# A change to a kernel

A Trainium2 kernel in Tile. Each change is traced through the code before it is run; then its result is given, and at the end why.

## The inputs

From the reference program:

~~~python
D_MODEL = 1024
BATCH = 1
SEQ = 256
DEPTH = 2
HEAD_DIM = 64
A_HEADS = 8
B_HEADS = 4
C_HEADS = 4
A_WIDTH = A_HEADS * HEAD_DIM
B_WIDTH = B_HEADS * HEAD_DIM
C_WIDTH = C_HEADS * HEAD_DIM
MIX_WIDTH = A_WIDTH + B_WIDTH + C_WIDTH
MOBA_BLOCK = 256
MOBA_TOPK = 3
MOBA_QCHUNK = 128
RET_CHUNK = 256
MLSTM_CHUNK = 128
PAD_MULT = 256
CONV_K = 4
RMS_EPS = 1e-6
HEAD_NORM_EPS = 1e-5
ROPE_BASE = 10000.0
SPLIT_SIZES = [A_WIDTH] * 4 + [B_WIDTH] * 4 + [C_WIDTH] * 5 + [C_HEADS, C_HEADS]
N_IN = sum(SPLIT_SIZES)
DEPTH_2 = 1
GRID_W = 64
D_MIX = D_MODEL
N_Q_HEADS = 8
N_KV_HEADS = 2
GQA_GROUP = N_Q_HEADS // N_KV_HEADS
ATTN_W = N_Q_HEADS * HEAD_DIM
KV_W = N_KV_HEADS * HEAD_DIM
LRU_W = D_MIX - ATTN_W
LRU_BLOCKS = 8
LRU_BW = LRU_W // LRU_BLOCKS
LRU_C = 8.0
CONV_W = 4
CONV_PAD_L = 2
ROPE_THETA = 10000.0
ROPE_HALF = HEAD_DIM // 2
Q_BLOCK = 128
N_EXPERTS = 32
TOP_K = 4
D_FF = D_MODEL
SWIGLU_ALPHA = 1.702
SWIGLU_LIMIT = 7.0
MOE_BLOCK = 256
NORM_EPS = 1e-5
def setup_inputs(seed=0):
    out = dict(first_inputs(seed))
    for name, value in second_inputs(seed + 1).items():
        if name != "x":
            out[name + "_2"] = value
    return out
def setup_inputs(seed=0):
    import zlib
    import numpy as np
    out = dict(_drawn_inputs(seed))
    spreads = {}
    factors = {'b_gate_2': 8.0, 'b_up_2': 24.172, 'b_down_2': 8.0}
    for name, (base, spread) in spreads.items():
        noise = np.random.default_rng([zlib.crc32(name.encode()), seed]).standard_normal(out[name].shape)
        drawn = base * np.exp(spread * noise) if base else spread * noise
        out[name] = __import__('jax').numpy.asarray(drawn.astype(out[name].dtype))
    for name, factor in factors.items():
        out[name] = (out[name] * factor).astype(out[name].dtype)
    return out
~~~

## The kernel

This version passes the check below. Parts that the changes do not touch are left out, as marked.

~~~python
from collections import deque
from contextlib import ExitStack
import numpy as np
import concourse.bass as bass
import concourse.tile as tile
from concourse import mybir
F32 = mybir.dt.float32
F32R = mybir.dt.float32r
I32 = mybir.dt.int32
AF = mybir.ActivationFunctionType
OP = mybir.AluOpType
AX = mybir.AxisListType
NEG = -1e30
CAP = 64
LOOK = 3
def _cols(v):
    return np.asarray(v).reshape(-1, 128).T
def _col_layout():
    at, off = {}, 0
# ... lines 20 to 22 left out
    ):
        at[name] = (off, n)
        off += n
    return at, off
# ... lines 27 to 31 left out
def _constants():
# ... lines 33 to 35 left out
    def add(name, a):
        a = np.asarray(a, f).reshape(128, -1)
        CST[name] = (sum(b.shape[1] for b in parts), a.shape[1])
        parts.append(a)
    add("ident", np.eye(128))
# ... lines 41 to 54 left out
    th = (f(1) / (f(10000.0) ** np.linspace(0, 1, 32, dtype=f))).astype(f)
    ang = pos[:, :, None] * th
# ... lines 57 to 60 left out
    add("ccos", np.concatenate([np.cos(a) for a in rc for _ in range(2)], axis=2))
# ... lines 62 to 64 left out
    add("owner", np.where(p[:, None] // 32 == p[None, :] // 32, p[:, None] % 32, -1))
    return np.ascontiguousarray(np.concatenate(parts, axis=1), dtype=f)
# ... lines 67 to 69 left out
SEC2 = [("q", 0, 512), ("kv", 512, 256), ("lx", 768, 512), ("lg", 1280, 512)]
SPLIT2 = "AV VV AV VG AV AG AG AG VG AG VG VV AG AG VG VG VG VG VV AV AG AG VV VV".split()
def _prep(i):
    a = {k: np.asarray(v) for k, v in i.items()}
    z = {}
    def tiles(w, c, n):
        return np.ascontiguousarray(w[:, c:c + n].reshape(2, 4, 128, n).transpose(0, 2, 1, 3).reshape(2, 128, 4 * n))
    for l in range(2):
        for name, c, n in SEC1:
            z[f"w{l}_{name}"] = tiles(a["w_in"][l], c, n)
        for h in range(2):
            z[f"w{l}_o{h}"] = tiles(a["w_out"][l], 512 * h, 512)
    w2 = a["w_in_2"][0]
    heads = np.concatenate([np.arange(64) + 64 * h for h in (0, 4, 1, 5, 2, 6, 3, 7)])
    for name, c, n in SEC2:
        z[f"w2_{name}"] = tiles(w2[:, heads] if name == "q" else w2, c, n)
    for h in range(2):
        z[f"w2_o{h}"] = tiles(a["w_out_2"][0], 512 * h, 512)
    for name in ("w_gate_2", "w_up_2", "w_down_2"):
        w = a[name][0].reshape(32, 4, 2, 128, 1024).transpose(0, 1, 3, 2, 4)
        z[name] = np.ascontiguousarray(w).reshape(32, 4, 128, 2048)
    z["w_router"] = a["w_router_2"][0].reshape(8, 128, 32).transpose(1, 0, 2).reshape(128, 256)
    bd = np.zeros((128, 2, 2, 4, 128), np.float32)
    for g, name in enumerate(("lru_wa_2", "lru_wi_2")):
        w = a[name][0]
        for h in range(2):
            bd[64 * h:64 * h + 64, :, g, :, 64 * h:64 * h + 64] = w[:, h::2].transpose(2, 0, 1, 3)
# ... lines 97 to 103 stand in the diff
        c[:, COLS[name][0] + off:COLS[name][0] + off + v.shape[1]] = v
    for l in range(2):
        put(f"norm{l}", a["norm_w"][l])
        put(f"y{l}", a["ret_norm_w"][l])
        put(f"y{l}", a["mlstm_norm_w"][l], 2)
        put(f"cw{l}", a["conv_w"][l])
        put(f"cb{l}", a["conv_b"][l])
    put("n1g", a["norm1_g_2"][0])
    put("final", a["final_norm_w"])
    put("cw2", a["conv_w_2"][0])
    put("cb2", a["conv_b_2"][0])
    put("ba", a["lru_ba_2"][0])
    put("bi", a["lru_bi_2"][0])
    put("lam", a["lru_lam_2"][0])
    put("og", a["attn_out_g_2"][0])
    put("og", a["lru_out_g_2"][0], 4)
    put("n2g", a["norm2_g_2"][0])
    put("slotp", np.arange(128) % 64)
    z["cols"] = c
    z["rows"] = np.concatenate([a["final_norm_w"], a["final_g_2"], a["gate_bias"][0], a["gate_bias"][1],
                                a["q_norm_g_2"][0], a["k_norm_g_2"][0], a["b_router_2"][0]])[None, :]
    z["x"] = np.ascontiguousarray(a["x"].reshape(2, 128, 1024).transpose(1, 0, 2))
    z["const"] = CONST
    return {k: np.ascontiguousarray(v) for k, v in z.items()}
class _Chains:
    def __init__(self):
        self.now, self.chains = 0, []
    def add(self, *steps, after=None):
        if after is not None and after in self.chains:
            after[0].extend(steps)
# ... lines 134 to 154 left out
def _build(tc, T, out):
    nc = tc.nc
    V, S, G, PE = nc.vector, nc.scalar, nc.gpsimd, nc.tensor
    ctx = ExitStack()
    keep = ctx.enter_context(tc.tile_pool(name="keep", bufs=1))
    small = ctx.enter_context(tc.tile_pool(name="small", bufs=2))
    big = ctx.enter_context(tc.tile_pool(name="big", bufs=1))
# ... lines 162 to 164 left out
    def sections(prefix, secs, pairs):
        for n, _, c in secs:
            for h in range(2):
                seq.extend([(len(order), 0), (len(order), 1)])
                order.append((f"{prefix}_{n}", h, c))
        at = {}
        for p in pairs:
            h = p // 4
            for c in range(2):
                if (c, h) not in at:
                    at[c, h] = len(order)
                    order.append((f"{prefix}_o{c}", h, 512))
                seq.append((at[c, h], p % 4 // 2))
# ... lines 178 to 185 left out
    def give(*slots):
        free.extend(slots)
        while free and nxt[0] < len(order):
# ... lines 189 to 192 left out
            for o in range(0, 4, m):
                nc.sync.dma_start(t[:, o * n:(o + m) * n], T[name][ix][:, o * n:(o + m) * n])
            loaded[nxt[0]] = (t, i)
            nxt[0] += 1
    def release(i):
        give(loaded.pop(i)[1])
# ... lines 199 to 201 left out
    nc.scalar.dma_start(cst[:, :128], T["const"][:, CST["ident"][0]:CST["ident"][0] + 128])
    for hf in range(2):
        nc.sync.dma_start(x[:, hf, :], T["x"][:, hf, :])
    nc.scalar.dma_start(cols, T["cols"])
    ident, before, slots, owner = (cst[:, o:o + 128] for o in range(0, 512, 128))
    give(0, 1, 2, 3)
    one = keep.tile([128, 256], F32, name="one")
    V.memset(one, 1.0)
    rbc = keep.tile([128, 256], F32, name="rbc")
    def col(name, j, n=1):
        return cols[:, COLS[name][0] + j:COLS[name][0] + j + n]
    def load_const(d, name):
        o, n = CST[name]
        nc.sync.dma_start(d, T["const"][:, o:o + n])
    def load_row(d, name, q=None):
        o, n = ROWS[name]
        (q or nc.scalar).dma_start(d, T["rows"][0:1, o:o + n].to_broadcast([128, n]))
    def sm(name, *shape, dt=F32, bufs=None):
        return small.tile([128, *shape], dt, name=name, bufs=bufs or 2)
    def rsqrt(y, v, n, room=None):
        i, t = room or (sm("rs_i", 20, dt=I32)[:, :n], sm("rs_t", 20)[:, :n])
        V.tensor_scalar(i, v.bitcast(I32), 1, None, op0=OP.arith_shift_right)
        V.tensor_scalar(y.bitcast(I32), i, -1.0, float(0x5F3759DF), op0=OP.mult, op1=OP.add)
        for _ in range(3):
# ... lines 226 to 228 left out
    def rstd(y, ss, n, width, eps):
        v = sm("ms", 20)[:, :n]
        V.tensor_scalar(v, ss, 1.0 / width, eps, op0=OP.mult, op1=OP.add)
# ... lines 232 to 234 left out
        V.tensor_scalar(s, y, 2.0, None, op0=OP.add)
        V.reciprocal(s, s)
        V.tensor_tensor(s, s, y, op=OP.mult)
        V.tensor_tensor(s2, s, s, op=OP.mult)
# ... lines 239 to 241 left out
        V.scalar_tensor_tensor(p, p, 1.0, s, op0=OP.add, op1=OP.mult)
        V.tensor_scalar(p, p, 2.0, None, op0=OP.mult)
        return p
    def sum_sq(ss, src, junk, on_act):
        if on_act:
            S.activation(junk, src, AF.Square, accum_out=ss)
        else:
            V.tensor_tensor_reduce(junk, src, src, 1.0, 0.0, OP.mult, OP.add, ss)
    p1 = ExitStack()
    ps = p1.enter_context(tc.tile_pool(name="ps", bufs=1, space=bass.MemoryType.PSUM))
    mid = p1.enter_context(tc.tile_pool(name="mid", bufs=2))
    def bank(tag, bufs=1):
        return ps.tile([128, 512], F32, name=tag, bufs=bufs)
    npj = [0]
    def pj(s=None):
        npj[0] += 1
        return bank("pj" + (s or "ab"[(npj[0] - 1) // 2 % 2]), 2)
    def sc():
        return bank("sc", 2)
# ... lines 261 to 266 left out
    def split_chunk():
# ... lines 268 to 276 left out
        if eh == "A":
            S.activation(h, w, AF.Copy)
        else:
            V.tensor_copy(h, w)
        (V if el == "V" else G).tensor_tensor(lo, w, h.bitcast(F32), op=OP.subtract)
        chunks.append((h, lo))
        done[i] = done.get(i, 0) + 1
        if done[i] == 2:
            release(i)
# ... lines 286 to 290 left out
    def mm3(d, ah, al, bh, bl, start, stop):
        PE.matmul(d, ah, bh, start=start, stop=False, skip_group_check=True)
        PE.matmul(d, ah, bl, start=False, stop=False, skip_group_check=True)
        PE.matmul(d, al, bh, start=False, stop=stop, skip_group_check=True)
    def sec_tok(a, n=512, s=None):
        t = [pj(s), pj(s)]
        for c in range(4):
            h, lo = next_chunk()
            for k in range(2):
                kt = 2 * c + k
                for hf in range(2):
                    q = slice(128 * hf, 128 * hf + 128)
# ... lines 303 to 305 left out
    def sec_feat(a, s=None):
        t = [pj(s), pj(s)]
        for c in range(4):
            h, lo = next_chunk()
            for k in range(2):
                kt = 2 * c + k
                for fb in range(4):
                    f = slice(128 * fb, 128 * fb + 128)
# ... lines 314 to 317 left out
    def split_T(t, dst, kt, g):
        S.activation(dst[0][:, kt, :], t, AF.Copy, scale=g)
        V.scalar_tensor_tensor(dst[1][:, kt, :], t, g, dst[0][:, kt, :].bitcast(F32), op0=OP.mult, op1=OP.subtract)
    def to_T(src, dst, kt, gain):
        t = two(bank("tr"))
        for i in range(2):
            for hf in range(2):
                PE.transpose(t[:, i, 128 * hf:128 * hf + 128], src(kt + i, hf), ident)
# ... lines 326 to 329 left out
    last = [None]
    def x_T(hf, t=None):
        if t is None:
            t = [two(bank("tr")), two(bank("pv")), two(sc()), two(sc())]
        for kt in range(8):
            last[0] = PE.transpose(t[kt // 2][:, kt % 2, 128 * hf:128 * hf + 128], x[:, hf, 128 * kt:128 * kt + 128], ident)
        return t
    def x_stats(eps, junk, bc=True, on_act=False):
        ss, r, rh = sm("ss", 2), sm("rr", 2), sm("rh", 2)
        for hf in range(2):
            sum_sq(ss[:, hf:hf + 1], x[:, hf, :], junk[:, hf, :], hf or on_act)
        rstd(r, ss, 2, 1024, eps)
        V.tensor_scalar(rh, r, 0.5, None, op0=OP.mult)
# ... lines 343 to 345 left out
    def spread(r):
        def step():
            t = bank("tr")
            for hf in range(2):
                PE.matmul(t[:, 128 * hf:128 * hf + 128], r[:, hf:hf + 1].to_broadcast([128, 128]), ident, start=True, stop=True)
            S.activation(rbc, t[:, 0:256], AF.Copy)
        todo.add((3, step))
    def out_proj(yT, pairs):
        t = [[pj(), pj()] for _ in range(2)]
        for j, p in enumerate(pairs[:-1]):
            if j == 2:
                todo.flush()
            for c in range(2):
                h, lo = next_chunk()
                for k in range(2):
                    for hf in range(2):
                        q = slice(128 * hf, 128 * hf + 128)
# ... lines 363 to 366 left out
        for hf in range(2):
            q = slice(128 * hf, 128 * hf + 128)
# ... lines 369 to 372 left out
        for hf in range(2):
# ... lines 374 to 376 left out
    def silu2(dst, src):
        t = mid.tile([128, 512], F32, name="th")[:, :src.shape[-1]]
        S.activation(t, src, AF.Tanh, scale=0.5)
        V.scalar_tensor_tensor(dst, t, 1.0, src, op0=OP.add, op1=OP.mult)
    def gate2(dst, src, r):
        t = mid.tile([128, 512], F32, name="t2")[:, :src.shape[-1]]
        S.activation(t, src, AF.Copy, scale=r)
        silu2(dst, t)
    def head_norm(y, gate, dst):
        v, g = (u.rearrange("p a (h d) -> p (a h) d", d=64) for u in (y, gate))
        st = {}
        def centre():
# ... lines 389 to 391 left out
            V.tensor_tensor(v, v, s1[:, :, None].to_broadcast([128, 8, 64]), op=OP.subtract)
            st["sq"] = mid.tile([128, 512], F32, name="t2")
            S.activation(st["sq"], y.rearrange("p a b -> p (a b)"), AF.Square)
        def scale():
# ... lines 396 to 398 left out
            G.tensor_tensor(g, g, r[:, :, None].to_broadcast([128, 8, 64]), op=OP.mult)
        def gated():
            V.scalar_tensor_tensor(dst, y, 0.5, gate, op0=OP.mult, op1=OP.mult)
        return [(1, centre), (2, scale), (3, gated)]
# ... lines 403 to 405 left out
    gbs = sm("gb", 2, 8, bufs=1)
# ... lines 407 to 413 left out
    nc.sync.dma_start(s21[:, :1920], T["const"][:, o:o + 1920])
    nc.sync.dma_start(s22[:, :1152], T["const"][:, o + 1920:o + 3072])
    nc.sync.dma_start(cst[:, 128:], T["const"][:, CST["before"][0]:CST["before"][0] + 384])
# ... lines 417 to 419 left out
    def hybrid(l, xt):
        hT, yT = parts(8), parts(10)
        for kt in range(8):
            split_T(xt[kt // 2][:, kt % 2, :], hT, kt, col(f"norm{l}", kt))
# ... lines 424 to 430 left out
        rt, bT = two(t13[:, 0:1024]), four(t13[:, 1024:2048])
# ... lines 432 to 442 left out
        def scores_T(pp, kT, qT, factor, w, k0):
            c0, n = (256, 128) if k0 else (0, 256)
            t = [sc(), sc()]
            for i in range(2):
                for b in range(2):
                    p = slice(64 * b, 64 * b + 64)
# ... lines 449 to 464 left out
        def gates1():
# ... lines 466 to 468 left out
            S.activation(a, a, AF.Exp, scale=-1.0)
            p = log1p(a.rearrange("p a b -> p (a b)"), 8)
            V.tensor_scalar(m, f, 0.0, None, op0=OP.min)
            V.tensor_tensor(f, m, two(p), op=OP.subtract)
        def gates2():
            t = bank("tr")
            for k in range(2):
                for hf in range(2):
                    o = 256 * k + 128 * hf
                    PE.transpose(t[0:4, o:o + 128], st["gz"][:, hf, 4 * k:4 * k + 4], ident)
            g4 = mid.tile([4, 512], F32, name="t2")
            S.activation(g4, t[0:4, :], AF.Copy)
            m = mid.tile([4, 4, 256], F32, name="apr")
            st["sm"] = m
            V.tensor_tensor_scan(m[:, 0, :], one[0:4, :], g4[:, 256:512], 0.0, OP.mult, OP.add)
            V.tensor_tensor(m[:, 1, :], g4[:, 0:256], m[:, 0, :], op=OP.subtract)
            V.tensor_tensor_scan(m[:, 2, :], one[0:4, :], m[:, 1, :], 0.0, OP.mult, OP.max)
            V.tensor_tensor(m[:, 3, :], m[:, 0, :], m[:, 2, :], op=OP.add)
        def gates3():
            t = bank("tr")
            for k, s in ((0, 1), (1, 3)):
                for hf in range(2):
                    o = 8 * k + 4 * hf
                    PE.transpose(t[:, o:o + 4], st["sm"][:, s, 128 * hf:128 * hf + 128], ident[0:4, 0:4])
            st["uc"], st["fl"] = sm("uc", 8), sm("fl", 8)
            V.tensor_copy(st["uc"], t[:, 0:8])
            S.activation(st["fl"], t[:, 8:16], AF.Exp, scale=-1.0)
        def gates4(i):
            t = two(sc())
            uc = st["uc"]
            for j in range(2):
                h = 2 * i + j
                PE.matmul(t[:, j, :], ident[0:4, h:h + 1].to_broadcast([4, 128]), st["sm"][:, 2, :], start=True, stop=True)
            for j in range(2):
                h = 2 * i + j
                V.scalar_tensor_tensor(wx[:, h, 0:256], t[:, j, :], uc[:, h:h + 1], mask, op0=OP.subtract, op1=OP.add)
                V.scalar_tensor_tensor(wx[:, h, 256:384], t[:, j, 128:256], uc[:, 4 + h:5 + h], mask[:, 0:128],
                                       op0=OP.subtract, op1=OP.add)
            S.activation(wx[:, 2 * i:2 * i + 2, :], wx[:, 2 * i:2 * i + 2, :], AF.Exp, scale=-1.0)
        def c_mix(hf):
            t = bank("pv")[:, :260].rearrange("p (h d) -> p h d", d=65)
# ... lines 510 to 515 left out
            V.tensor_tensor(heads(hc[:, hf, :]), t[:, :, 0:64], q[:, :, None].to_broadcast([128, 4, 64]), op=OP.mult)
            G.tensor_tensor(hc[:, hf, :], hc[:, hf, :], co[:, hf, :], op=OP.mult)
        def b_T(j):
            t = two(bank("tr"))
            for i in range(2):
                for hf in range(2):
                    PE.transpose(t[:, i, 128 * hf:128 * hf + 128], rt[:, hf, 128 * (2 * j + i):128 * (2 * j + i) + 128], ident)
            S.activation(bT[:, 2 * j:2 * j + 2, :], t, AF.Copy)
        def b_mix():
            t = bank("pv")
# ... lines 526 to 530 left out
            S.activation(hb.rearrange("p a b -> p (a b)"), t, AF.Copy)
        def a_scores(hf, g):
# ... lines 533 to 536 left out
            for i in range(2):
                for b in range(2):
                    p = slice(64 * b, 64 * b + 64)
                    PE.matmul(t[b][:, 256 * i:256 * i + n], aq[p, 2 * g + i, 128 * hf:128 * hf + 128], ak[p, 2 * g + i, 0:n],
                              start=True, stop=True)
            mx, su = sm("amx", 4), sm("asum", 4, bufs=4)
# ... lines 543 to 551 left out
        def a_trans(hf, g, kb):
            t = bank("tr")
            for j in range(4):
                PE.transpose(t[:, 128 * j:128 * j + 128], st["pr", hf, g][:, j, 128 * kb:128 * kb + 128], ident)
# ... lines 556 to 558 left out
            else:
                S.activation(d, t, AF.Copy)
        def a_mix(hf):
            t = bank("pv")
# ... lines 563 to 569 left out
            G.tensor_tensor(g, g, q[:, :, None].to_broadcast([128, 8, 64]), op=OP.mult)
            V.scalar_tensor_tensor(y[:, hf, 0:512], t, 0.5, gA[:, hf, :], op0=OP.mult, op1=OP.mult)
        V.memset(cv[:, :, :, 64:65], 1.0)
        t = sec_tok(hT)
        for hf in range(2):
            S.activation(cv[:, hf, :, 0:64], heads(t[hf][:, 0:256]), AF.Copy, scale=r[:, hf:hf + 1])
            S.activation(co[:, hf, :], t[hf][:, 256:512], AF.Tanh, scale=rh[:, hf:hf + 1])
        G.tensor_scalar(co, co, 0.5, 0.5, op0=OP.mult, op1=OP.add)
        t = sec_feat(hT)
        rb = rbc[:, None, :].to_broadcast([128, 2, 256])
# ... lines 580 to 583 left out
        t = sec_tok(hT, 264)
        gz = sm("gz", 2, 8)
        st["gz"] = gz
        for hf in range(2):
# ... lines 588 to 593 left out
        t = sec_tok(hT)
        todo.finish(c_conv)
        for hf in range(2):
            s, o = heads(t[hf]), heads(rt[:, hf, :])
            cs = rcos[:, None, 64 * hf:64 * hf + 64].to_broadcast([128, 8, 64])
# ... lines 599 to 601 left out
            for a, b in ((0, 32), (32, 0)):
                V.scalar_tensor_tensor(heads(r1)[:, :, a:a + 32], s[:, :, b:b + 32], r[:, hf:hf + 1],
                                       sn[:, :, a:a + 32].to_broadcast([128, 8, 32]), op0=OP.mult, op1=OP.mult)
            G.tensor_tensor(rt[:, hf, :], rt[:, hf, :], r1, op=OP.add)
# ... lines 606 to 608 left out
        todo.add((2, c_last), after=c_sc)
        st["b_T"] = todo.add((3, lambda: b_T(0)), (1, lambda: b_T(1)))
        t = sec_tok(hT)
        for hf in range(2):
            S.activation(bv[:, hf, :], t[hf][:, 0:256], AF.Copy, scale=r[:, hf:hf + 1])
# ... lines 614 to 618 left out
        t = sec_feat(hT)
        for i in range(2):
            V.scalar_tensor_tensor(aq[:, 2 * i:2 * i + 2, :], t[i], 0.125, rb, op0=OP.mult, op1=OP.mult)
        t = sec_feat(hT)
# ... lines 623 to 628 left out
        t = sec_tok(hT)
        for hf in range(2):
            gate2(gA[:, hf, :], t[hf], r[:, hf:hf + 1])
        t = sec_tok(hT)
        todo.flush()
        for hf in range(2):
            S.activation(av[:, hf, :], t[hf], AF.Copy, scale=r[:, hf:hf + 1])
        todo.add((2, lambda: a_mix(0)), (1, lambda: a_mix(1)), (3, lambda: to_T(ysrc, yT, 0, None)), (1, lambda: to_T(ysrc, yT, 2, None)))
        out_proj(yT, PAIRS1)
    def mixer(xt):
        hT, yT = parts(8), parts(10)
        gain = sm("gain", 8, bufs=1)
        V.tensor_tensor(gain, col("n1g", 0, 8), col("final", 0, 8), op=OP.mult)
        for kt in range(8):
            split_T(xt[kt // 2][:, kt % 2, :], hT, kt, gain[:, kt:kt + 1])
# ... lines 644 to 647 left out
        t13, t14, t15, t16, t17, t18, t21, t22, t23 = (slot(i) for i in (13, 14, 15, 16, 17, 18, 21, 22, 23))
# ... lines 649 to 656 left out
        la = [four(t18[:, 1024:2048]), four(t22[:, 1024:2048])]
        li = [four(t22[:, 0:1024]), four(t23[:, 0:1024])]
        lt = [four(t23[:, 1024:2048]), four(t17[:, 0:1024])]
        lw = t21.rearrange("p (d g b f) -> p d g b f", d=2, g=2, b=4)
        nc.scalar.dma_start(t21, T["lru_w"])
        load_const(flat(cc), "ccos")
        load_const(flat(cs), "csin")
        lam, hb = sm("lam", 3, 8, bufs=1), sm("hb", 2, 8, bufs=1)
        l, m4 = col("lam", 0, 8), lam[:, 1, :]
        V.scalar_tensor_tensor(lam[:, 0, :], l, -1.0, l, op0=OP.mult, op1=OP.max)
        S.activation(lam[:, 0, :], lam[:, 0, :], AF.Exp, scale=-1.0)
        p = log1p(lam[:, 0, :], 8)
        V.tensor_scalar(m4, l, -1.0, 0.0, op0=OP.mult, op1=OP.max)
        V.tensor_tensor(m4, m4, p, op=OP.add)
        V.tensor_scalar(m4, m4, 4.0, None, op0=OP.mult)
# ... lines 672 to 674 left out
        for j, g in enumerate(("qg", "kg")):
            gr = t17[:, 1536 + 64 * j:1600 + 64 * j]
            load_row(gr, g)
            G.tensor_tensor(ct[:, j], cc, gr[:, None, :].to_broadcast([128, 2, 64]), op=OP.mult)
            for c in range(0, 64, 16):
                o = c + 16 if c % 32 == 0 else c - 16
                G.tensor_tensor(sn[:, j, :, c:c + 16], cs[:, :, c:c + 16], gr[:, None, o:o + 16].to_broadcast([128, 2, 16]),
                                op=OP.mult)
        st = {}
        def conv(b):
            w = lambda j: col("cw2", 4 * j + b)
            V.tensor_scalar(xc[:, b, :], cx[:, b, :], w(2), col("cb2", b), op0=OP.mult, op1=OP.add)
            for j, d, c in ((0, slice(2, 256), slice(0, 254)), (1, slice(1, 256), slice(0, 255)), (3, slice(0, 255), slice(1, 256))):
                V.scalar_tensor_tensor(xc[:, b, d], cx[:, b, c], w(j), xc[:, b, d], op0=OP.mult, op1=OP.add)
        def gate_pre(d, b):
# ... lines 690 to 693 left out
            a, i, tt = la[d][:, b, :], li[d][:, b, :], lt[d][:, b, :]
            S.activation(a, t[:, 0, :], AF.Tanh, scale=0.5, bias=hb[:, 0, j:j + 1])
            S.activation(i, t[:, 1, :], AF.Tanh, scale=0.5, bias=hb[:, 1, j:j + 1])
            S.activation(tt, a, AF.Tanh, scale=lam[:, 1, j:j + 1], bias=lam[:, 1, j:j + 1])
            S.activation(a, a, AF.Exp, scale=lam[:, 2, j:j + 1], bias=lam[:, 2, j:j + 1])
        def scan_in(d):
            a, i, tt, q = flat(la[d]), flat(li[d]), flat(lt[d]), flat(hs[d])
            V.scalar_tensor_tensor(i, i, 1.0, flat(xc), op0=OP.add, op1=OP.mult)
            G.tensor_tensor(q, a, a, op=OP.mult)
            V.scalar_tensor_tensor(tt, q, 1.0, tt, op0=OP.add, op1=OP.mult)
            S.activation(tt, tt, AF.Sqrt, scale=0.25)
            (V if d else G).tensor_tensor(i, i, tt, op=OP.mult)
        def scan(d):
            for b in range(4):
                o = slice(None, None, -1) if d else slice(None)
                V.tensor_tensor_scan(hs[d][:, b, o], la[d][:, b, o], li[d][:, b, o], 0.0, OP.mult, OP.add)
        qn = sm("qn", 2, 10, bufs=1)
        def rope():
            v, (s1, o) = qk.rearrange("p a (h d) -> p a h d", d=64), (two(u[:, 0:1280]) for u in (flat(y), t14))
            ss, sq = sm("qs", 2, 10, bufs=1), t14[:, 1280:1920]
            for hf in range(2):
                S.activation(sq, qk[:, hf, :], AF.Square)
                V.tensor_reduce(ss[:, hf, :], heads(sq), axis=AX.X, op=OP.add)
            for hf in range(2):
                for j, h0, n in ((0, 0, 8), (1, 8, 2)):
                    h = slice(h0, h0 + n)
                    V.tensor_tensor(heads(s1[:, hf, :])[:, h, :], v[:, hf, h, :], ct[:, j, hf, :][:, None, :].to_broadcast([128, n, 64]),
# ... lines 721 to 723 left out
                    for b in range(2):
                        V.tensor_tensor(o4[:, :, :, b, :], v4[:, :, :, 1 - b, :], s4[:, None, :, b, :].to_broadcast([128, n, 2, 16]),
                                        op=OP.mult)
                V.tensor_tensor(qk[:, hf, :], s1[:, hf, :], o[:, hf, :], op=OP.add)
            rstd(flat(qn), flat(ss), 20, 64, 1e-6)
            for hf in range(2):
                k = v[:, hf, 8:10, :]
                V.tensor_tensor(k, k, qn[:, hf, 8:10, None].to_broadcast([128, 2, 64]), op=OP.mult)
        def rope_T(blocks):
            t = bank("tr")
            for i, b in enumerate(blocks):
                for hf in range(2):
                    o = 256 * i + 128 * hf
                    PE.transpose(t[:, o:o + 128], qk[:, hf, 128 * b:128 * b + 128], ident)
            n = len(blocks)
            S.activation(aT[:, blocks[0]:blocks[0] + n, :], t[:, :256 * n].rearrange("p (a b) -> p a b", b=256), AF.Copy,
                         scale=0.125 if blocks[0] < 4 else 1.0)
        def scores(hf, g):
            pr = mid.tile([128, 4, 256], F32, name="apr")
            mx, su = sm("amx", 4), sm("asum", 4, bufs=4)
            st["pr", hf, g], st["sum", hf, g] = pr, su
            for b in range(2):
                t, p = sc(), slice(64 * b, 64 * b + 64)
# ... lines 747 to 751 left out
                for i in range(2):
                    j = 2 * i + b
                    S.activation(pr[:, j, :], t[:, 256 * i:256 * i + 256], AF.Exp, bias=mx[:, j:j + 1],
                                 scale=qn[:, hf, 4 * g + j:4 * g + j + 1], accum_out=su[:, j:j + 1])
        def trans(hf, g, kb):
            t = bank("tr")
            for j in range(4):
                PE.transpose(t[:, 128 * j:128 * j + 128], st["pr", hf, g][:, j, 128 * kb:128 * kb + 128], ident)
# ... lines 760 to 762 left out
            else:
                S.activation(d, t, AF.Copy)
        def mixed(hf):
            t = bank("pv")
# ... lines 767 to 775 left out
            for b in range(2):
                V.tensor_tensor(heads(y[:, hf, 256 * b:256 * b + 256]), heads(t[:, 256 * b:256 * b + 256]),
                                q[:, b::2][:, :, None].to_broadcast([128, 4, 64]), op=OP.mult)
        def out_norm(c):
            ss, q = sm("oss", 2), sm(f"orr{c}", 2, bufs=1)
            jk = t13 if c else flat(mid.tile([128, 4, 256], F32, name="apr"))
            for hf in range(2):
                sum_sq(ss[:, hf:hf + 1], y[:, hf, 512 * c:512 * c + 512], jk[:, 512 * hf:512 * hf + 512], hf)
            rstd(q, ss, 2, 512, 1e-5)
# ... lines 785 to 787 left out
        rb = rbc[:, None, :].to_broadcast([128, 2, 256])
        def s_lx():
            t = sec_feat(hT, "b")
            for i in range(2):
                V.tensor_tensor(cx[:, 2 * i:2 * i + 2, :], t[i], rb, op=OP.mult)
        def s_q():
            t = sec_tok(hT, s="b")
            for hf in range(2):
                S.activation(qk[:, hf, 0:512], t[hf], AF.Copy, scale=r[:, hf:hf + 1])
        def s_kv():
            t = sec_tok(hT, 256, "a")
            for hf in range(2):
                S.activation(qk[:, hf, 512:640], t[hf][:, 0:128], AF.Copy, scale=r[:, hf:hf + 1])
                S.activation(va[:, hf, :], t[hf][:, 128:256], AF.Copy, scale=r[:, hf:hf + 1])
        def s_lg():
            t = sec_tok(hT, s="a")
            for hf in range(2):
                g = gl[:, hf, :]
                u, z = (mid.tile([128, 512], F32, name=n) for n in ("t2", "th"))
                S.activation(z, t[hf], AF.Copy, scale=r[:, hf:hf + 1])
                S.activation(u, z, AF.Square)
                V.tensor_scalar(u, u, 0.044715, 1.0, op0=OP.mult, op1=OP.add)
                G.tensor_tensor(u, z, u, op=OP.mult)
                S.activation(u, u, AF.Tanh, scale=0.7978845608028654)
                V.scalar_tensor_tensor(g, u, 1.0, z, op0=OP.add, op1=OP.mult)
        def lru_out(hf):
            t = bank("pv")
            for b in range(4):
                PE.transpose(t[:, 128 * b:128 * b + 128], hs[0][:, b, 128 * hf:128 * hf + 128], ident)
# ... lines 817 to 825 left out
        for hf, order in ((0, ((0, 0), (0, 1), (1, 0), (1, 1))), (1, ((0, 0), (1, 0), (1, 1), (0, 1)))):
# ... lines 827 to 853 left out
        for c in (PAIRS2[0] // 4, PAIRS2[2] // 4):
            t = [[pj(), pj()] for _ in range(2)]
            for p in (4 * c, 4 * c + 2):
                w = [next_chunk(), next_chunk()]
                for hf in range(2):
                    q = slice(128 * hf, 128 * hf + 128)
# ... lines 860 to 869 left out
    def two_norms():
        u, fg, junk = two(slot(12)), slot(23)[:, 0:1024], slot(23)[:, 1024:2048]
        load_row(fg, "final")
        ss, v, q = (sm(n, 4, bufs=1) for n in ("ss4", "v4", "r4"))
        for hf in range(2):
            V.tensor_tensor(u[:, hf, :], x[:, hf, :], fg, op=OP.mult)
            S.activation(junk, x[:, hf, :], AF.Square, accum_out=ss[:, hf:hf + 1])
            S.activation(junk, u[:, hf, :], AF.Square, accum_out=ss[:, 2 + hf:3 + hf])
        V.tensor_scalar(v[:, 0:2], ss[:, 0:2], 1.0 / 1024, 1e-6, op0=OP.mult, op1=OP.add)
        V.tensor_scalar(v[:, 2:4], ss[:, 2:4], 1.0 / 1024, None, op0=OP.mult)
        V.scalar_tensor_tensor(v[:, 2:4], v[:, 0:2], 1e-5, v[:, 2:4], op0=OP.mult, op1=OP.add)
        rsqrt(q, v, 4)
        for hf in range(2):
# ... lines 883 to 885 left out
    def busy(ins, n, t):
        with tc.issue_after(ins.ins) if ins else ExitStack():
            for _ in range(n):
                PE.matmul(t[:, 0:128], one[:, 0:128], one[:, 0:128], start=True, stop=True)
    for l in range(2):
        if not l:
            busy(None, 6, bank("pjb", 2))
        t = x_T(0)
        x_T(1, t)
        if not l:
            busy(last[0], 8, bank("pjb", 2))
        hybrid(l, t)
    t = x_T(0)
    x_T(1, t)
    mixer(t)
    p1.close()
    ps = ctx.enter_context(tc.tile_pool(name="pm", bufs=1, space=bass.MemoryType.PSUM))
    ew = ctx.enter_context(tc.tile_pool(name="ew", bufs=1))
    bias = ew.tile([128, 2, 512], F32R, name="bias")
    gates, rank = (sm(n, 2, 32, bufs=1) for n in ("gates", "rank"))
    count = small.tile([1, 32], I32, name="count", bufs=1)
    t22, t23 = slot(22), slot(23)
    xh = slot(12).rearrange("p (a b) -> p a b", a=2)
    def yw(dt):
        t = ew.tile([128, 1024], dt, name="yw")
        return t[:, 0:512], t[:, 512:1024]
    raw = ew.tile([128, 1024], F32, name="yw")[:, 0:512]
# ... lines 913 to 921 stand in the diff
        lg, mr = (t22[:, o:o + 72].rearrange("p (a b) -> p a b", a=2) for o in (1312, 1384))
        mask, m8, sel, nv = (t22[:, o:o + n].rearrange("p (a b) -> p a b", a=2)
                             for o, n in ((1456, 64), (1520, 16), (1536, 16), (1552, 4)))
        nc.scalar.dma_start(wr, T["w_router"])
        load_row(br, "br")
        nc.scalar.dma_start(raw, T["bias"])
        r, _ = x_stats(1e-5, xh, False, True)
        tt = [bank(n) for n in ("a00", "a01", "a10", "a11")]
        x_T(0, [two(t) for t in tt])
        x_T(1, [two(t) for t in tt])
        for kt in range(8):
            t = two(tt[kt // 2])[:, kt % 2, :]
            if kt % 2:
                V.tensor_scalar(xT[:, kt, :], t, col("n2g", kt), None, op0=OP.mult)
            else:
                S.activation(xT[:, kt, :], t, AF.Copy, scale=col("n2g", kt))
        for hf in range(2):
            V.tensor_scalar(xh[:, hf, :], x[:, hf, :], r[:, hf:hf + 1], None, op0=OP.mult)
        t = G1
        for hf in range(2):
# ... lines 942 to 948 stand in the diff
        for hf in range(2):
            V.scalar_tensor_tensor(lg[:, hf, 0:32], t[:, 32 * hf:32 * hf + 32], r[:, hf:hf + 1], br, op0=OP.mult, op1=OP.add)
            V.max(m8[:, hf, :], lg[:, hf, 0:32])
            V.tensor_copy(sel[:, hf, 0:4], m8[:, hf, 0:4])
            V.match_replace(mr[:, hf, :], sel[:, hf, :], lg[:, hf, :], 100.0 * NEG)
            V.tensor_tensor(mask[:, hf, :], mr[:, hf, 0:32], lg[:, hf, 0:32], op=OP.not_equal)
            V.tensor_scalar(nv[:, hf, 0:1], m8[:, hf, 0:1], -1.0, None, op0=OP.mult)
            S.activation(gates[:, hf, :], lg[:, hf, 0:32], AF.Exp, bias=nv[:, hf, 0:1])
            V.scalar_tensor_tensor(gates[:, hf, :], gates[:, hf, :], 1.0, mask[:, hf, :], op0=OP.mult, op1=OP.mult,
                                   accum_out=nv[:, hf, 1:2])
            V.reciprocal(nv[:, hf, 1:2], nv[:, hf, 1:2])
            V.tensor_scalar(gates[:, hf, :], gates[:, hf, :], nv[:, hf, 1:2], None, op0=OP.mult)
        t = U1
        PE.matmul(t[:, 0:32], before, mask[:, 0, :], start=True, stop=True)
        PE.matmul(t[:, 32:64], one[:, 0:128], mask[:, 0, :], start=True, stop=False)
# ... lines 964 to 983 stand in the diff
        V.tensor_copy(hi, gates)
        V.tensor_copy(d[:, 2:4, 0:32], hi.bitcast(F32))
        V.tensor_tensor(d[:, 2:4, 32:64], gates, hi.bitcast(F32), op=OP.subtract)
        for k in range(4):
            PE.transpose(t[0:64, 128 * k:128 * k + 128], d[:, k, :], ident)
        V.tensor_copy(rg, t[0:64, :])
# ... lines 990 to 1036 stand in the diff
                for k in range(2):
                    PE.matmul(d, own, bias[:, k, 256 * m:256 * m + 256], start=False, stop=False, skip_group_check=True)
            for q in range(4):
# ... lines 1040 to 1057 stand in the diff
        v = V.scalar_tensor_tensor(h, th, 1.0, h, op0=OP.add, op1=OP.mult)
        V.tensor_scalar(th, tt[1], 7.0, -7.0, op0=OP.min, op1=OP.max)
        V.scalar_tensor_tensor(h, th, 1.0, h, op0=OP.add, op1=OP.mult)
# ... lines 1061 to 1076 stand in the diff
                for j in range(2):
# ... lines 1078 to 1087 stand in the diff
                for c in range(2):
                    p = slice(64 * c, 64 * c + 64)
                    last[0] = PE.matmul(total[hf][c], back[p, 128 * hf:128 * hf + 128], yp[k][p, :], start=False, stop=stop and k == 1,
                              skip_group_check=True)
# ... lines 1092 to 1162 stand in the diff
def kernel(**inputs):
    import concourse.bacc as _bacc
    from concourse.bass_utils import run_bass_kernel_spmd as _run
    nc = _bacc.Bacc("TRN2", target_bir_lowering=False, num_devices=1)
    arrays = {f"in_{k}_dram": v for k, v in _prep(inputs).items()}
    args = {k[3:-5]: nc.dram_tensor(k, v.shape, mybir.dt.from_np(v.dtype), kind="ExternalInput").ap() for k, v in arrays.items()}
    o = nc.dram_tensor("out_0_dram", _OUTS[0][0], F32, kind="ExternalOutput").ap()
    with tile.TileContext(nc) as tc:
        _build(tc, args, o)
    r = _run(nc, [arrays], core_ids=[0])
    return r.results[0]["out_0_dram"]
~~~

## The check

Each version is built for the chip and then run in the instruction-level simulator with its race detector on. The run must end, and the outputs must be finite and agree with the reference within bounds. A version can fail by a data race, a semaphore race, a deadlock, NaN or inf, wrong values, a read of memory that it has not written, or a refusal by the build. The simulator fills memory that was never written with NaN and refuses most reads of bytes that still belong to an earlier tile. Tile gives a tile its slot at its first write; tiles of one tag take their slots in the order in which the code first writes them, while other ready work may be reordered; a deadlock over slots is found when the kernel is built.

## Change 1, to the kernel above

~~~diff
--- before.py
+++ after.py
@@ -97,7 +97,7 @@
     z["lru_w"] = bd.reshape(128, 2048)
     b = np.stack([a["b_gate_2"][0], a["b_up_2"][0]], axis=1).reshape(32, 2, 4, 256).transpose(2, 0, 1, 3)
     z["bias"] = b.reshape(128, 512)
-    z["b_down"] = a["b_down_2"][0]
+    z["b_down"] = a["b_down_2"][0].reshape(32, 4, 256).transpose(1, 0, 2).reshape(128, 256)
     c = np.zeros((128, NCOLS), np.float32)
     def put(name, v, off=0):
         v = _cols(v)
@@ -913,9 +913,14 @@
     def split_bias():
         S.activation(bias[:, 0], raw, AF.Copy)
         V.tensor_tensor(bias[:, 1], raw, bias[:, 0].bitcast(F32), op=OP.subtract)
-    G1, U1 = bank("g"), bank("u")
+    G1, U1, M1, M2 = (bank(n) for n in ("g", "u", "m1", "m2"))
     for t in (G1, U1):
         V.memset(t[:, 256:512], 0.0)
+    for t in (M1, M2):
+        V.memset(t, 0.0)
+    eps = ew.tile([128, 1], F32, name="eps")
+    V.memset(eps, 1e-5)
+    nc.scalar.dma_start(rbc, T["b_down"])
     def router():
         xT = t23.rearrange("p (k t) -> p k t", k=8)
         wr, br = t22[:, 1024:1280], t22[:, 1280:1312]
@@ -942,7 +947,7 @@
             for kt in range(8):
                 ins = PE.matmul(t[:, 32 * hf:32 * hf + 32], xT[:, kt, 128 * hf:128 * hf + 128], wr.rearrange("p (k e) -> p k e", k=8)[:, kt, :],
                           start=kt == 0, stop=kt == 7)
-            busy(ins, 8 if hf else 4, bank("m2"))
+            busy(ins, 8 if hf else 4, M2)
         for k in range(4):
             V.memset(lg[:, :, 32 + k:33 + k], NEG * (k + 1))
             V.memset(sel[:, :, 4 + k:5 + k], NEG * (k + 1))
@@ -964,20 +969,18 @@
         PE.matmul(t[:, 32:64], before, mask[:, 1, :], start=False, stop=True)
         for hf in range(2):
             ins = PE.matmul(t[0:1, 64:96], one[:, 0:1], mask[:, hf, :], start=hf == 0, stop=hf == 1)
-        busy(ins, 4, bank("m2"))
+        busy(ins, 4, M2)
         V.scalar_tensor_tensor(rank, mask, -1000.0, t[:, 0:64].rearrange("p (a b) -> p a b", a=2), op0=OP.mult, op1=OP.add)
         V.tensor_scalar(rank, rank, 1000.0, None, op0=OP.add)
         V.tensor_copy(count, t[0:1, 64:96])
     router()
-    b_down = t22[0:32, 1024:2048]
-    nc.scalar.dma_start(b_down, T["b_down"])
     gain = cols[:, COLS["n2g"][0]:COLS["n2g"][0] + 8]
     xTs = [t22[:, o:o + 1024].rearrange("p (k n) -> p k n", k=8) for o in (0, 1024)]
-    hid, th, hT, hTm = (t23[:, o:o + 512] for o in range(0, 2048, 512))
+    hid, th, hT, hm1 = (t23[:, o:o + 512] for o in range(0, 2048, 512))
     hot = ew.tile([128, 2, 2, 64], F32, name="hot")
     rg, sel = ew.tile([64, 512], F32R, name="rg"), ew.tile([64, 32], F32R, name="sel")
     def rank_rows():
-        t, d = bank("m2"), ew.tile([128, 4, 64], F32, name="backm")
+        t, d = M2, ew.tile([128, 4, 64], F32, name="backm")
         hi = ew.tile([128, 2, 64], F32R, name="hj")[:, :, 0:32]
         V.memset(d[:, 0:2, 32:64], 0.0)
         V.tensor_copy(d[:, 0:2, 0:32], rank)
@@ -990,47 +993,52 @@
         for k in (0, 32):
             V.tensor_copy(sel[k:k + 32, :], ident[k:k + 32, k:k + 32])
     total = [[bank(f"a{hf}{c}") for c in range(2)] for hf in range(2)]
-    def last_bias():
-        t, gT = bank("m1"), one[0:32, :]
-        for hf in range(2):
-            PE.transpose(t[0:32, 128 * hf:128 * hf + 128], gates[:, hf, :], ident)
-        V.tensor_copy(gT, t[0:32, 0:256])
-        for hf in range(2):
-            for c in range(2):
-                PE.matmul(total[hf][c], gT[:, 128 * hf:128 * hf + 128], b_down[:, 512 * c:512 * c + 512], start=True, stop=False,
+    def last_bias(h):
+        if not h:
+            gx = ew.tile([128, 256], F32, name="backm").rearrange("p (a q) -> p a q", a=2)
+            V.tensor_copy(gx.rearrange("p a (q e) -> p a q e", q=4), gates[:, :, None, :].to_broadcast([128, 2, 4, 32]))
+            for hf in range(2):
+                PE.transpose(M1[:, 128 * hf:128 * hf + 128], gx[:, hf, :], ident)
+            V.tensor_copy(one, M1[:, 0:256])
+        for q in (h, h + 2):
+            p = slice(32 * q, 32 * q + 32)
+            for hf in range(2):
+                PE.matmul(total[hf][q // 2][:, 256 * h:256 * h + 256], one[p, 128 * hf:128 * hf + 128], rbc[p, :], start=False, stop=False,
                           skip_group_check=True)
     def one_hots(b):
         for hf in range(2):
             V.tensor_tensor(hot[:, hf], rank[:, hf, 2 * b:2 * b + 2, None].to_broadcast([128, 2, 64]),
                             slots[:, None, 0:64].to_broadcast([128, 2, 64]), op=OP.is_equal)
+    at = [None]
     def places(e, j):
-        t, m = bank("m2"), "m" if j else ""
+        t, m = M2, "m" if j > 1 else ""
+        if j != 1:
+            at[0] = ew.tile([128, 1], F32, name="g" + m, bufs=2), ew.tile([128, 256], F32R, name="back" + m, bufs=1 if j else 2)
+        g, back = at[0]
         PE.matmul(t, sel[:, e:e + 1].to_broadcast([64, 128]), rg, start=True, stop=True)
-        back = ew.tile([128, 256], F32R, name="back" + m, bufs=1 if j else 2)
-        g = ew.tile([128, 1], F32, name="g" + m, bufs=2)
         V.tensor_scalar(back, t[:, 0:256], -64.0 * j, col("slotp", 0), op0=OP.add, op1=OP.is_equal)
         V.tensor_tensor_reduce(t[:, 256:512], back.bitcast(F32), t[:, 256:512], 1.0, 0.0, OP.mult, OP.add, g)
         return g, back
     def pick(b, q):
-        t = bank("m1").rearrange("p (k n) -> p k n", k=4)
+        t = M1.rearrange("p (k n) -> p k n", k=4)
         for i in range(4):
             kt = 4 * q + i
             for hf in range(2):
-                PE.matmul(t[:, i, :], xh[:, hf, 128 * kt:128 * kt + 128], hot[:, hf].rearrange("p e s -> p (e s)"), start=hf == 0, stop=hf == 1)
+                last[0] = PE.matmul(t[:, i, :], xh[:, hf, 128 * kt:128 * kt + 128], hot[:, hf].rearrange("p e s -> p (e s)"), start=hf == 0, stop=hf == 1)
         V.tensor_tensor(xTs[b % 2][:, 4 * q:4 * q + 4, :], t, gain[:, 4 * q:4 * q + 4, None].to_broadcast([128, 4, 128]), op=OP.mult)
     def pick_more(e, j, xT):
         r, hj = sm("rj", 2), ew.tile([128, 2, 64], F32, name="hj")
         V.tensor_scalar(r, rank[:, :, e], -64.0 * j, None, op0=OP.add)
         for hf in range(2):
             V.tensor_scalar(hj[:, hf, :], slots[:, 0:64], r[:, hf:hf + 1], None, op0=OP.is_equal)
-        t = bank("m1").rearrange("p (k n) -> p k n", k=8)
+        t = M1.rearrange("p (k n) -> p k n", k=8)
         for kt in range(8):
             for hf in range(2):
                 PE.matmul(t[:, kt, :], xh[:, hf, 128 * kt:128 * kt + 128], hj[:, hf, :], start=hf == 0, stop=hf == 1)
         xT = xT.rearrange("p (k n) -> p k n", k=8)
         V.tensor_tensor(xT, t, gain[:, :, None].to_broadcast([128, 8, 64]), op=OP.mult)
         return xT
-    def product(t, own, xT, w, m, j):
+    def product(t, own, xT, w, m, j, label=None, hint="LikelyTaken"):
         d = t[:, 256 * j:256 * j + 256]
         for kt in range(8):
             if kt == 6:
@@ -1040,18 +1048,8 @@
                 o = 1024 * (kt % 2) + 256 * q
                 last[0] = PE.matmul(d[32 * q:32 * q + 32, :], xT(kt, j), w[4 * m + kt // 2][:, o:o + 256], start=kt == 0, stop=kt == 7,
                                     skip_group_check=True)
-    def up(own, xT, w, n, j, label, between=None):
-        tt = [G1, U1]
-        for m in range(2):
-            product(tt[m], own, xT, w, m, 0)
-            if not m:
-                foresee(label, last[0], mybir.EngineType.PE, n > 64 * j + 32)
-            if between and not m:
-                between()
-        with tc.If(n > 64 * j + 32, label=label):
-            for m in range(2):
-                product(tt[m], own, xT, w, m, 1)
-        return tt
+                if label and not kt and not q:
+                    foresee(label, last[0], PEE, hint)
     def gated(tt, h, label=None):
         V.tensor_scalar(h, tt[0], 7.0, None, op0=OP.min)
         a = S.activation(th, h, AF.Tanh, scale=0.851)
@@ -1061,16 +1059,14 @@
         if label:
             foresee(label, v, mybir.EngineType.DVE)
             foresee(label, a, mybir.EngineType.Activation)
-    def turned(h, d):
-        t = G1
+    def turned(h, d, t):
         d = d.rearrange("p (j b q t) -> p j b q t", j=2, b=2, q=4)
         for c in range(4):
             PE.transpose(t[:, 128 * c:128 * c + 128], h[:, 128 * c:128 * c + 128], ident)
         S.activation(d[:, 0], t[:, 0:256], AF.Copy, scale=0.5)
         V.tensor_scalar(d[:, 1], t[:, 256:512], 0.5, None, op0=OP.mult)
         return d
-    def down(a, w, g):
-        t = U1
+    def down(a, w, t):
         for kt in range(8):
             q, b = divmod(kt, 2)
             for c in range(2):
@@ -1078,10 +1074,11 @@
                     o = 64 * c + 32 * j
                     PE.matmul(t[o:o + 32, :], a[:, j, b, q, :], w[8 + q][:, 1024 * b + 512 * c:1024 * b + 512 * c + 512],
                               start=kt == 0, stop=kt == 7, skip_group_check=True)
-        yp = yw(F32R)
-        S.activation(yp[0], t, AF.Copy, scale=g)
-        V.scalar_tensor_tensor(yp[1], t, g, yp[0].bitcast(F32), op0=OP.mult, op1=OP.subtract)
-        return yp
+        return t
+    def weighted(yp, t, g):
+        a = S.activation(yp[0], t, AF.Copy, scale=g)
+        v = V.scalar_tensor_tensor(yp[1], t, g, yp[0].bitcast(F32), op0=OP.mult, op1=OP.subtract)
+        return v, a
     def scatter(back, yp, stop=False):
         for hf in range(2):
             for k in range(2):
@@ -1092,71 +1089,100 @@
     def foresee(label, ins, engine, hint="LikelyTaken"):
         with tc.issue_after(ins.ins):
             tc.mark_branch_hint_location(label, hint=hint, engines=[engine])
-    def more(e, own, w, n, np, j):
-        with tc.If(n > CAP * j, label=f"more{e}_{j}"):
-            xT, hm = yw(F32)
-            xT = pick_more(e, j, xT)
+    def rest(e, own, w, n, j):
+        xT, hm = yw(F32)
+        xT = pick_more(e, j, xT)
+        hm = hm if j > 1 else hm1
+        f = lambda kt, k: xT[:, kt, 32 * k:32 * k + 32]
+        for m in range(2):
+            product((M1, M2)[m], own, f, w, m, 0)
+        with tc.If(n > CAP * j + 32):
+            for m in range(2):
+                product((M1, M2)[m], own, f, w, m, 1)
+        gated((M1, M2), hm)
+        if j > 1:
+            a = turned(hm, th, M1)
+            t = down(a, w, M2)
             g, back = places(e, j)
-            t = up(own, lambda kt, k: xT[:, kt, 32 * k:32 * k + 32], w, np, j, f"half{e}_{j}")
-            gated(t, hm)
-            scatter(back, down(turned(hm, hTm), w, g))
-            if j < 3:
-                more(e, own, w, n, np, j + 1)
+            yp = yw(F32R)
+            weighted(yp, t, g)
+            scatter(back, yp)
+        if j < 3:
+            with tc.If(n > CAP * (j + 1)):
+                rest(e, own, w, n, j + 1)
     one_hots(0)
     rank_rows()
     for q in range(2):
         pick(0, q)
     split_bias()
-    back = None
     fr = t22[:, 0:1024]
+    PEE = mybir.EngineType.PE
+    def new_own(e):
+        own = ew.tile([128, 128], F32R, name="own", bufs=2)
+        V.tensor_scalar(own, owner, float(e), None, op0=OP.is_equal)
+        return own
+    own = new_own(0)
     for e in range(32):
         i0 = nsec + 12 * e
         w = [loaded[i0 + k][0] for k in range(12)]
         b, i = divmod(e, 2)
+        n = nc.values_load(count[0:1, e:e + 1], min_val=0, max_val=256, skip_runtime_bounds_check_because="a count of 256 tokens")
         if not i and b < 15:
             one_hots(b + 1)
         if e == 30:
             load_row(fr, "final2")
-        own = ew.tile([128, 128], F32R, name="own")
-        V.tensor_scalar(own, owner, float(e), None, op0=OP.is_equal)
-        np = nc.values_load(count[0:1, e:e + 1], engines=[mybir.EngineType.PE], min_val=0, max_val=256)
         xT = xTs[b % 2][:, :, 64 * i:64 * i + 64]
-        before_it, new = back, []
-        t = up(own, lambda kt, k: xT[:, kt, 32 * k:32 * k + 32], w, np, 0, f"half{e}_0", lambda: new.extend(places(e, 0)))
-        g, back = new
-        gated(t, hid, f"more{e}_1")
-        if not e:
-            last_bias()
+        f = lambda kt, k: xT[:, kt, 32 * k:32 * k + 32]
+        product(G1, own, f, w, 0, 0, f"one{e}", n > 32)
         if e:
-            scatter(before_it, yp)
-            foresee(f"more{e}_1", last[0], mybir.EngineType.PE)
+            scatter(back, yp)
+        if e in (3, 5):
+            last_bias(e // 4)
+        g, back = places(e, 0)
+        product(U1, own, f, w, 1, 0)
+        with tc.If(n > 32, label=f"one{e}"):
+            product(G1, own, f, w, 0, 1, f"more{e}")
+            product(U1, own, f, w, 1, 1)
+            with tc.If(n > CAP, label=f"more{e}"):
+                rest(e, own, w, n, 1)
+        for k in range(8):
+            release(i0 + k)
+        gated((G1, U1), hid, f"down{e}")
         if b < 15:
             pick(b + 1, i)
-        a = turned(hid, hT)
-        n = nc.values_load(count[0:1, e:e + 1], min_val=0, max_val=256)
-        more(e, own, w, n, np, 1)
-        for k in range(8):
-            release(i0 + k)
-        yp = down(a, w, g)
+            foresee(f"down{e}", last[0], PEE)
+        a = turned(hid, hT, G1)
+        if e < 31:
+            next_own = new_own(e + 1)
+        t = down(a, w, U1)
+        yp = yw(F32R)
+        v, s = weighted(yp, t, g)
+        foresee(f"one{e + 1}", v, mybir.EngineType.DVE) if e < 31 else None
+        with tc.If(n > CAP, label=f"down{e}"):
+            scatter(back, yp)
+            a = turned(hm1, th, M1)
+            t = down(a, w, M2)
+            places(e, 1)
+            weighted(yp, t, g)
         for k in range(8, 12):
             release(i0 + k)
+        own = next_own
     scatter(back, yp, True)
-    eps = t23[:, 1556:1557]
-    V.memset(eps, 1e-5)
-    junk, ss, v, rr, ri, rt = t23[:, 1024:1536], *(t23[:, o:o + 4] for o in range(1536, 1556, 4))
+    junk, ss, v, rr, ri, rt = t23[:, 0:512], *(t23[:, o:o + 4] for o in range(512, 532, 4))
     for hf in range(2):
         for c in range(2):
             d, o = x[:, hf, 512 * c:512 * c + 512], ss[:, 2 * hf + c:2 * hf + c + 1]
             V.tensor_tensor(d, d, total[hf][c], op=OP.add)
             S.activation(junk, d, AF.Square, accum_out=o)
-            V.scalar_tensor_tensor(v[:, hf:hf + 1], o, 1.0 / 1024, v[:, hf:hf + 1] if c else eps, op0=OP.mult, op1=OP.add)
-            G.tensor_tensor(xh[:, hf, 512 * c:512 * c + 512], d, fr[:, 512 * c:512 * c + 512], op=OP.mult)
     for hf in range(2):
         r, i, q = (a[:, hf:hf + 1] for a in (rr, ri, rt))
+        for c in range(2):
+            V.scalar_tensor_tensor(v[:, hf:hf + 1], ss[:, 2 * hf + c:2 * hf + c + 1], 1.0 / 1024, v[:, hf:hf + 1] if c else eps,
+                                   op0=OP.mult, op1=OP.add)
         rsqrt(r, v[:, hf:hf + 1], 1, (i.bitcast(I32), q))
-        a, b = xh[:, hf, 0:512], xh[:, hf, 512:1024]
-        S.activation(a, a, AF.Copy, scale=r)
-        V.tensor_scalar(b, b, r, None, op0=OP.mult)
+        for c in range(2):
+            o = slice(512 * c, 512 * c + 512)
+            V.scalar_tensor_tensor(xh[:, hf, o], x[:, hf, o], r, fr[:, o], op0=OP.mult, op1=OP.mult)
         nc.sync.dma_start(out[0, 128 * hf:128 * hf + 128, :], xh[:, hf, :])
     ctx.close()
 _OUTS = [((1, 256, 1024), "float32")]
~~~

### Trace

1. Hunks in order.
- `_prep`: `z["b_down"]` goes from [32,1024] to [128,256]; partition 32q+e holds columns 256q to 256q+255.
- PSUM: `M1` and `M2` become single held tiles beside `G1` and `U1`, all memset. `eps` is a new [128,1] tile, and `rbc` is refilled from `b_down`.
- Router: `busy` goes into `M2`, and `t22[0:32, 1024:2048]` is no longer used for the bias.
- `hTm` becomes `hm1` (t23 columns 1536:2048); `rank_rows` uses `M2`.
- `last_bias(h)`: replicated gates, `one` overwritten, and matmuls now carry `start=False`.
- `places`: `at[0]` holds the (g, back) pair, renewed when `j != 1`, and `t` is `M2`.
- `up` is removed. `product`, `turned`, `down` and `weighted` take banks, and `rest` replaces `more`.
- Main loop: `own` has bufs=2, there are two outermost Ifs per expert, and bias is added at e = 3 and 5.
- Tail: `eps`, `junk` and the final scaling change.

2. Bias layout. `reshape(32,4,256).transpose(1,0,2)` puts q outermost, then expert. `gx` repeats the 32 gates four times, so the transpose gives partition 32q+e = gate e. `one[p]` and `rbc[p]` with p = 32q..32q+31 share start partitions 0, 32, 64 and 96. Output columns: q=0 goes to total[hf][0] 0:256 with h=0; q=2 to total[hf][1] 0:256 with h=0; q=1 and q=3 go to 256:512 with h=1. The calls `last_bias(e // 4)` at e=3 and e=5 give h=0 and h=1. All four are covered, once each.

3. Does overwriting `one` harm a reader? Router `busy` and the counts precede it in the code, and the gate scans are long past. No printed reader after e=3 wants ones. `rbc` has its last printed reader in the mixer, and the DMA is an ordinary tile dependency. Both are safe.

4. Who opens the accumulation in `total`? Before the change, `last_bias` at e=0 wrote all four banks with `start=True`, and the scatters followed with `start=False`. Now the first writer is `scatter(back, yp)` at e=1, whose matmul reads `start=False`. `last_bias` at e=3 is also `start=False`. No memset names `total`; the memsets are for `G1`, `U1`, `M1` and `M2`. The tags a00 to a11 were last written by `x_T` in the router.

5. State of those bits at e=1. Each bank received four fp32 transposes: columns 0:128 and 256:384 from `x_T(0)`, then 128:256 and 384:512 from `x_T(1)`. The Trainium skill's PSUM page says an fp32 transpose sets the bits, and a matmul without `first_mm` adds where a bit is set. If each transpose opens its own group, the last leaves columns 384:512 set. If none does, more are set. In either case the e=1 scatter adds expert 0's output to transposed x in at least those columns. The tail then does `V.tensor_tensor(d, d, total[hf][c], op=OP.add)`. Stale x of ordinary size lands in the result, with finite values. The flag that the transpose helper passes is not printed, but neither setting clears its own columns.

6. Product order. G1 half 0, then U1 half 0, then both second halves under `n > 32`. A `start` in half 1 clears bits of half 0, which is already finished. With n ≤ 32 the second half holds memset or older finite values. Its slots are masked by a zero in `back`, since no rank matches. No NaN arises here.

7. Does `M2` survive in the overflow path? In the `down{e}` block:
`t = down(a, w, M2)` writes all 128 partitions × 512 columns. Then `places(e, 1)` sets `t = M2` and runs `PE.matmul(t, sel[...], rg, start=True, stop=True)` over the same 512 columns. Next `weighted(yp, t, g)` reads `M2`. The down result has been replaced by rank and gate rows before it is read. Tile orders these accesses, so this is no race; the wrong contents are read. `rest` with j > 1 has the same order.

8. Which pair does `places(e, 1)` fill? Trace for e=0: `places(0, 0)` sets `at[0]` to g/back. `rest(j=1)` is traced unconditionally and nests to j=2 and j=3, whose `places` set `at[0]` to gm/backm. So `places(e, 1)` in `down{e}` writes the j=3 pair, and its return value is dropped. The next iteration's `scatter(back, yp)` uses the j=0 `back`. An expert with over 64 tokens therefore gets garbage for its second block. Whether a count exceeds 64 is a matter of data; the mean is 256·4/32 = 32.

9. Slots. `yw` has one slot: expert e-1's scatter is traced before `rest` takes `yw(F32)`, and `yp = yw(F32R)` comes after `rest`. The new `own` with bufs=2: `new_own(e+1)` follows the products of e, and the tile it displaces belongs to e-1. At e=31 `own = next_own` reuses an existing name. `back` with bufs=2: e's `places` follows the scatter of e-1. No cyclic wait appears.

10. `hm1` and `th`. The `rest(j=1)` result sits in t23 1536:2048. Main `gated` writes `hid` and `th`, and main `turned` writes `hT` (1024:1536). `hm1` is intact at `down{e}`, where `th` is free to receive the turn. Weight releases: the first eight come after `rest`, and the last four after `down{e}`. But `rest` with j > 1 uses w[8..11], still held. Good.

11. Tail. `junk` in t23 0:512 and statistics in 512:532 overlap dead `hid` and `th`. `eps` is memset early. `fr` is t22 0:1024, loaded at e=30, when `xTs[0]` was last needed at b=14 (e=29); b=15 uses `xTs[1]`. The loop is consistent.

12. Weighing. The missing opening of `total` (steps 4 and 5) is met on every schedule and every input. The clobbered `M2` and misdirected `at[0]` are met only with more than 64 tokens at one expert. Both give finite wrong numbers. A checker that treats the first accumulate as a read of the earlier tile could name it differently, but accumulation by bits points to values. The forecast is a finished run whose output disagrees with the reference.

Verdict before the run: it gives wrong values (chance of passing: 10 in 100).

### Result

The version read memory that it had not written, or went out of bounds.

~~~text
RuntimeError: Attempt to read data for psum tensor a00_4106 (id: 195) accessed memory that's potentially conflicting with
  - a00_4005 (line 254, 
~~~

## Trying a fix

Step 4 found the missing opening. The read of `a00_4106` is the accumulation into `total[0][0]`; `a00_4005` is likely the router's tile, but the message is cut there. All four `total` banks share the slip. Zeroing serves every branch, whereas a start flag would need a fixed first scatter.

~~~diff
--- before.py
+++ after.py
@@ -994,4 +994,6 @@
             V.tensor_copy(sel[k:k + 32, :], ident[k:k + 32, k:k + 32])
     total = [[bank(f"a{hf}{c}") for c in range(2)] for hf in range(2)]
+    for t in total[0] + total[1]:
+        V.memset(t, 0.0)
     def last_bias(h):
         if not h:
~~~

Each `total` tile gets its slot and zeros at the memset, after the router's tile is finished. A set bit then adds to zero and a clear bit overwrites, so the first matmul is right on either path. No bank is added. The overflow faults of steps 7 and 8 remain: an expert with more than 64 tokens would give wrong values. That risk holds the chance down. Chance of passing: 50 in 100.

The patched version gave wrong values.

~~~text
output 0 (1, 256, 1024): relative error 9.341e-01 (under 2e-2 is asked for); farthest at (0, 5, 521): 1.915457010269165 for -4.142663955688477
~~~

### A second try, on top of the first

The first fault is gone: no read of `a00_4106` is refused, and a second fault shows. The message gives only an error of 0.9341 and the farthest point, (0, 5, 521), so the place is inferred. Steps 7 and 8 name it. `places` fills all 512 columns of `M2` after `down(a, w, M2)` and before `weighted` reads them, in `rest` and in `down{e}`. Unchosen ranks lie near 1000 there, so the scattered rows are garbage that the last norm cannot undo. The tracing of `rest` also leaves `at[0]` on the `gm`/`backm` pair of j = 3, so `places(e, 1)` never refills the `g` and `back` that the next scatter uses. With the pair held in `at[0]` and reused for the second block, a repair must call `places` before `down`, after the first block's scatter, and keep `at[0]` for j = 0.

~~~diff
--- before.py
+++ after.py
@@ -1015,7 +1015,10 @@
     def places(e, j):
         t, m = M2, "m" if j > 1 else ""
+        pair = at[0]
         if j != 1:
-            at[0] = ew.tile([128, 1], F32, name="g" + m, bufs=2), ew.tile([128, 256], F32R, name="back" + m, bufs=1 if j else 2)
-        g, back = at[0]
+            pair = ew.tile([128, 1], F32, name="g" + m, bufs=2), ew.tile([128, 256], F32R, name="back" + m, bufs=1 if j else 2)
+        if not j:
+            at[0] = pair
+        g, back = pair
         PE.matmul(t, sel[:, e:e + 1].to_broadcast([64, 128]), rg, start=True, stop=True)
         V.tensor_scalar(back, t[:, 0:256], -64.0 * j, col("slotp", 0), op0=OP.add, op1=OP.is_equal)
@@ -1105,6 +1108,6 @@
         if j > 1:
             a = turned(hm, th, M1)
+            g, back = places(e, j)
             t = down(a, w, M2)
-            g, back = places(e, j)
             yp = yw(F32R)
             weighted(yp, t, g)
@@ -1163,7 +1166,7 @@
         with tc.If(n > CAP, label=f"down{e}"):
             scatter(back, yp)
+            places(e, 1)
             a = turned(hm1, th, M1)
             t = down(a, w, M2)
-            places(e, 1)
             weighted(yp, t, g)
         for k in range(8, 12):
~~~

`gated` has read `M2` before `places` takes it, and `down` then overwrites it whole, so `weighted` reads the product. `places(e, 1)` refills the `g` and `back` of j = 0 after the first block is scattered, and the next scatter adds the second block. No tile is added, and `back` keeps its two slots. The risk is a further fault behind the same error, since the message names no expert; the bias layout and the tail hold when recounted. Chance of passing: 84 in 100.

The patched version passed the check.

The pass confirms the zeroed `total` banks and the overflow patch, whose two parts were not tested apart; no chip ran it. It cures both faults and keeps the change. "must call `places` before `down`" holds only while both use `M2`. "a start flag would need a fixed first scatter" is false: an unconditional opening matmul before every scatter could carry it. The first patch adds four memsets before accumulation; the second makes `places(e, 1)` wait for the first block's scatter, which the reused `back` needs.

## Why change 1 failed

The check refuses most reads of bytes that still belong to an earlier tile. A `start=False` matmul whose target has set bits takes the old contents as its addend, so it is such a read. Before the change, `last_bias` at e=0 stood ahead of every scatter and opened all four banks over 512 columns with `start=True`.

A chip would be harmed too (not run). The Trainium skill's PSUM page says that an fp32 transpose sets `has_written`, and that a matmul without `first_mm` adds where the bit is set. Transposed x would be summed into the output. After a memset to zero, adding and overwriting give the same sum.

The second fault is one of program order. The accesses to one held bank keep the order of the code, two TensorE accesses by queue order alone, so a result overwritten ahead of its reader is lost without any race. A pair kept in Python state follows the tracing, which enters every `If`, whatever the count is at run time.

The trace in hindsight. Steps 4 and 5 reached the first cause; step 12 turned it into the wrong outcome. It said "accumulation by bits points to values" and treated a refusal by the checker as a side possibility. The refusal comes before any output is compared.

Step 4 also errs in calling the e=1 scatter the first writer. At e=0, `rest` with j > 1 and the `down{e}` block both hold a `scatter` under count conditions; e=1 is only the first unconditional one.

Steps 7 and 8 were right about the second faults. Step 8 left open whether a count exceeds 64. The wrong values of the first try, and the pass once the overflow path alone was changed, show that the check's data reach it. The patched version has neither fault.

To carry over. When a change moves or reflags the matmul that opened a PSUM accumulator, find the new first write of that tile on every path. If it has `start=False` over an earlier tile's set bits, expect this simulator to refuse the read before values are compared.
